# A change to a kernel

A Trainium2 kernel in Tile for eight cores. Each change is traced through the code before it is run; then its result is given, and at the end why.

## The inputs

From the reference program:

~~~python
D_MODEL = 1024
BATCH = 1
SEQ = 1024
DEPTH = 1
HEAD_DIM = 64
N_Q_HEADS = D_MODEL // HEAD_DIM
N_KV_HEADS = 2
GQA_GROUP = N_Q_HEADS // N_KV_HEADS
WINDOW = 128
ATTN_WIDTH = N_Q_HEADS * HEAD_DIM
KV_WIDTH = N_KV_HEADS * HEAD_DIM
N_BUCKETS = 32
MAX_DISTANCE = 128
SGU_WIDTH = D_MODEL
SGU_GROUPS = 8
SGU_GROUP_DIM = SGU_WIDTH // SGU_GROUPS
CHUNK = 128
N_BRANCHES = 2
EPS = 1e-6
NEG_INF = -1e30
SPLITS = (ATTN_WIDTH, KV_WIDTH, KV_WIDTH, ATTN_WIDTH, SGU_WIDTH, SGU_WIDTH, SGU_WIDTH, D_MODEL, D_MODEL)
IN_COLS = 2 * ATTN_WIDTH + 2 * KV_WIDTH + 3 * SGU_WIDTH + N_BRANCHES * D_MODEL
kernel_name = "hybrid_swa_sink_gmlp_gated_block"
_drawn_inputs = setup_float32
def setup_float32(seed: int = 0) -> dict:
    key = jax.random.key(0)
    ks = jax.random.split(key, 16)
    f32 = jnp.float32
    nrm = lambda k, shape, s: jax.random.normal(k, shape, f32) * s
    return {
        "x": nrm(ks[0], (BATCH, SEQ, D_MODEL), 1.0),
        "rel_bias": nrm(ks[1], (N_BUCKETS, N_Q_HEADS), 0.5),
        "pre_norm": 1.0 + nrm(ks[2], (DEPTH, D_MODEL), 0.05),
        "post_norm": 1.0 + nrm(ks[3], (DEPTH, D_MODEL), 0.05),
        "w_in": nrm(ks[4], (DEPTH, D_MODEL, IN_COLS), D_MODEL ** -0.5),
        "sinks": nrm(ks[5], (DEPTH, N_Q_HEADS), 0.5),
        "sgu_ln_g": 1.0 + nrm(ks[6], (DEPTH, SGU_WIDTH), 0.05),
        "sgu_ln_b": nrm(ks[7], (DEPTH, SGU_WIDTH), 0.02),
        "w_spatial": nrm(ks[8], (DEPTH, SGU_GROUPS, CHUNK, CHUNK), CHUNK ** -0.5),
        "b_spatial": 1.0 + nrm(ks[9], (DEPTH, SGU_GROUPS, CHUNK), 0.1),
        "w_branch_a": nrm(ks[10], (DEPTH, ATTN_WIDTH, D_MODEL), ATTN_WIDTH ** -0.5),
        "w_branch_b": nrm(ks[11], (DEPTH, SGU_WIDTH, D_MODEL), SGU_WIDTH ** -0.5),
        "w_out": nrm(ks[12], (DEPTH, D_MODEL, D_MODEL), D_MODEL ** -0.5),
    }
def setup_float32(seed=0):
    import zlib
    import numpy as np
    out = dict(_drawn_inputs(seed))
    spreads = {}
    factors = {'sinks': 8.0, 'sgu_ln_g': 2.929, 'sgu_ln_b': 7.314}
    for name, (base, spread) in spreads.items():
        noise = np.random.default_rng([zlib.crc32(name.encode()), seed]).standard_normal(out[name].shape)
        drawn = base * np.exp(spread * noise) if base else spread * noise
        out[name] = __import__('jax').numpy.asarray(drawn.astype(out[name].dtype))
    for name, factor in factors.items():
        out[name] = (out[name] * factor).astype(out[name].dtype)
    return out
def setup_inputs():
    return {k: jnp.asarray(v).astype(jnp.bfloat16) for k, v in setup_float32(0).items()}
~~~

## The kernel

This version passes the check below.

~~~python
import numpy as np
import ml_dtypes
import concourse.bass as bass
from concourse import mybir
from concourse.libnrt import (
    PhysicalAddress,
    get_dma_mask_from_physical,
    logical_to_physical_core_id,
)
BF = mybir.dt.bfloat16
F32 = mybir.dt.float32
ACT = mybir.ActivationFunctionType
ALU = mybir.AluOpType
EPS = 1e-6
NEG = -1e30
WINDOW = 128
N_BUCKETS = 32
MAX_DISTANCE = 128
ROWS = ("core_a", "core_b")
OFF_Q, OFF_K, OFF_V, OFF_GA, OFF_U, OFF_VB, OFF_GB, OFF_MA, OFF_MB = (
    0, 1024, 1152, 1280, 2304, 3328, 4352, 5376, 6400)
def input_shard_spec():
    return {
        "x": (None, ROWS, None),
        "rel_bias": (None, "hbm"),
        "sinks": (None, "hbm"),
        "sgu_ln_g": (None, "hbm"),
        "sgu_ln_b": (None, "hbm"),
        "w_spatial": (None, "hbm", None, None),
        "b_spatial": (None, "hbm", None),
        "w_branch_a": (None, None, "hbm"),
        "w_branch_b": (None, None, "hbm"),
    }
def _peer(arm, rank):
    base = arm.logical - arm.logical % 8
    phys = logical_to_physical_core_id(base + rank, arm.node_id_4)
    pa = PhysicalAddress.from_phys(phys, arm.node_id_4)
    return pa, get_dma_mask_from_physical(arm.pa.phys, phys)
def _mask_between(arm, src, dst):
    base = arm.logical - arm.logical % 8
    s = logical_to_physical_core_id(base + src, arm.node_id_4)
    d = logical_to_physical_core_id(base + dst, arm.node_id_4)
    return get_dma_mask_from_physical(s, d)
def _bucket(dist):
    max_exact = N_BUCKETS // 2
    large = max_exact + (np.log(np.maximum(dist, max_exact) / max_exact)
                         / np.log(MAX_DISTANCE / max_exact)
                         * (N_BUCKETS - max_exact)).astype(np.int32)
    large = np.minimum(large, N_BUCKETS - 1)
    return np.where(dist < max_exact, dist, large).astype(np.int32)
def _constants():
    bf = ml_dtypes.bfloat16
    t = np.arange(384)
    dist = 255 - t
    ok = (dist >= 0) & (dist < WINDOW)
    buck = _bucket(np.clip(dist, 0, None))
    onehot = np.zeros((33, 384), np.float32)
    onehot[buck[ok], t[ok]] = 1.0
    onehot[32, ~ok] = 1.0
    flags = np.zeros((8, 128), np.float32)
    flags[0:2] = NEG
    return onehot.astype(bf), flags
def kernel(tc, ins, outs):
    nc = tc.nc
    POOL, SP = mybir.EngineType.Pool, mybir.EngineType.SP
    PE, V, S, G = nc.tensor, nc.vector, nc.scalar, nc.gpsimd
    x, w_in, out = ins["x"], ins["w_in"], outs[0]
    onehot_np, flags_np = _constants()
    onehot_d = nc.inline_tensor(onehot_np, name="c_onehot")
    flags_d = nc.inline_tensor(flags_np, name="c_flags")
    scr = nc.dram_tensor("bias_scr", [8, 384], BF)
    pace_d = nc.dram_tensor("pace_scr", [16, 8], BF)
    pace_f = nc.dram_tensor("pace_scr_f", [16, 8], F32)
    tags = {"w_vb": "wA", "w_o": "wA", "w_q": "wB", "w_ba": "wB", "w_u": "wC", "w_mb": "wC"}
    with (
        tc.sbuf_pool(name="sb", bufs=1) as sb,
        tc.sbuf_pool(name="wk", bufs=2) as wk,
        tc.psum_pool(name="ps", bufs=8) as pp,
        tc.manual_schedule(),
    ):
        x_sb = sb.tile([128, 2, 1024], BF, name="x_sb")
        ident = sb.tile([128, 128], BF, name="ident")
        gTr = sb.tile([8, 128], BF, name="gTr")
        rel = sb.tile([128, 8], BF, name="rel")
        onehot = sb.tile([128, 384], BF, name="onehot")
        warm = sb.tile([128, 256], BF, name="warm")
        V.memset(warm[:], 0.0)
        V.memset(rel[:], 0.0)
        V.memset(rel[32:33, :], NEG)
        V.memset(onehot[:], 0.0)
        nc.sync.dma_start(out=x_sb[:, 0, 0:512], in_=x[0, 0:128, 0:512])
        nc.scalar.dma_start(out=x_sb[:, 0, 512:1024], in_=x[0, 0:128, 512:1024])
        nc.gpsimd.dma_start(out=gTr[:], in_=ins["pre_norm"][0, :].rearrange("(k p) -> k p", p=128))
        nc.scalar.dma_start(out=x_sb[:, 1, :], in_=x[0, 128:256, :])
        flip = sb.tile([128, 128], BF, name="flip")
        causal = sb.tile([128, 128], BF, name="causal")
        ones = sb.tile([128, 128], BF, name="ones")
        G.memset(ones[:], 1.0)
        G.affine_select(out=ident[:], in_=ones[:], pattern=[[1, 128]], base=0, channel_multiplier=-1,
                        compare_op=ALU.is_equal, fill=0.0)
        nc.gpsimd.dma_start(out=rel[0:32, :], in_=ins["rel_bias"][:, :])
        nc.gpsimd.dma_start(out=onehot[0:33, :], in_=onehot_d[:, :])
        G.affine_select(out=flip[:], in_=ones[:], pattern=[[1, 128]], base=-127, channel_multiplier=1,
                        compare_op=ALU.is_equal, fill=0.0)
        G.affine_select(out=causal[:], in_=ones[:], pattern=[[1, 128]], base=0, channel_multiplier=-1,
                        compare_op=ALU.is_ge, fill=0.0)
        pid = nc.sync.partition_id()
        half = nc.sync.snap(pid % 2)
        c512 = nc.sync.snap(half * 512)
        r512 = nc.sync.snap(512 - half * 512)
        w_src = w_in[0].rearrange("(k p) c -> p k c", p=128)
        def w_tile(name, width=512):
            return sb.tile([128, 8, width], BF, name=name, tag=tags.get(name, name))
        def load_k(t, off, chunks):
            n = 8 // chunks
            for i in range(chunks):
                nc.sync.dma_start(out=t[:, i * n:(i + 1) * n, :],
                                  in_=w_src[:, i * n:(i + 1) * n, bass.ds(half * 512 + off, 512)])
        def load_c(t, off, width=512, chunks=2, parts=None):
            n = width // chunks
            for i in parts or range(chunks):
                nc.sync.dma_start(out=t[:, :, i * n:(i + 1) * n],
                                  in_=w_src[:, :, bass.ds(half * width + off + i * n, n)])
        def load_rows(t, src):
            for j, off in ((0, c512), (1, r512)):
                nc.sync.dma_start(out=t[:, 4 * j:4 * j + 4, :],
                                  in_=src[0, bass.ds(off, 512), :].rearrange("(k p) c -> p k c", p=128))
        def load(name, shape, src, dtype=BF):
            t = sb.tile(shape, dtype, name=name)
            nc.sync.dma_start(out=t[:], in_=src)
            return t
        w_vb = w_tile("w_vb")
        load_k(w_vb, OFF_VB, 4)
        paces = []
        def pace(src):
            i = len(paces)
            paces.append(src)
            nc.sync.dma_start(out=(pace_f if src.dtype == F32 else pace_d)[i:i + 1, 0:src.shape[-1]], in_=src)
        w_ga, w_ma, w_bb = (w_tile(n) for n in ("w_ga", "w_ma", "w_bb"))
        brev = sb.tile([128, 8, 256], BF, name="brev")
        postg = sb.tile([128, 512], BF, name="postg")
        xr = sb.tile([128, 512], BF, name="xr")
        pgq = sb.tile([128, 256], BF, name="pgq")
        epst = sb.tile([128, 1], F32, name="epst")
        G.memset(epst[:], EPS)
        xr2 = sb.tile([128, 2, 256], BF, name="xr2")
        st_own = sb.tile([128, 2, 6], F32, name="st_own")
        st_rem = sb.tile([128, 2, 6], F32, name="st_rem")
        kv_own = sb.tile([128, 2, 192], BF, name="kv_own")
        kv_halo = sb.tile([128, 192], BF, name="kv_halo")
        V.memset(kv_halo[:], 0.0)
        gb_own = sb.tile([128, 4, 256], BF, name="gb_own")
        gb_rem = sb.tile([128, 4, 256], BF, name="gb_rem")
        ga_own = sb.tile([128, 4, 256], BF, name="ga_own")
        ga_rem = sb.tile([128, 4, 256], BF, name="ga_rem")
        blocks = ((0, 128), (128, 64), (192, 64))
        m_own = [sb.tile([128, 4, n] if i == 0 else [128, 2, 4, 32], BF, name=f"m_own{i}") for i, (_, n) in enumerate(blocks)]
        m_rem = [sb.tile([128, 4, n if i == 0 else 32], BF, name=f"m_rem{i}") for i, (_, n) in enumerate(blocks)]
        m_sel = [None] + [sb.tile([128, 4, 32], BF, name=f"m_sel{i}") for i in (1, 2)]
        ss_own = [sb.tile([128, 1], BF if i else F32, name=f"ss_own{i}") for i in range(3)]
        ss_rem = sb.tile([128, 1], F32, name="ss_rem")
        fin = [None] + [sb.tile([128, 256], BF, name=f"fin{i}") for i in (1, 2)]
        allr = [[sb.tile([128, 2, 1024], BF, name=f"allr0{h}") for h in range(2)]]
        for i in (1, 2):
            both = sb.tile([128, 2, 1024], BF, name=f"allr{i}")
            allr.append([both[64 * h:64 * h + 64] for h in range(2)])
        shared = [st_rem, kv_halo, gb_rem, ga_rem, *m_rem, ss_rem, *allr[0], *allr[1], *allr[2]]
        neghalf = sb.tile([128, 2], F32, name="neghalf")
        G.memset(neghalf[:], -0.5)
        scrap = sb.tile([128, 1], F32, name="scrap")
        def rsqrt_pool(dst, src, scale):
            G.tensor_scalar(dst, src, scale, EPS, ALU.mult, ALU.add)
            G.tensor_tensor(dst, dst, neghalf[:, 0:dst.shape[1]], ALU.pow)
        with tc.collective(replica_groups=[list(range(8))], shared_outs=[t[:] for t in shared], sems=10) as cc:
            s_kv, s_p, s_q, s_r, s_o = *cc.sems[0:4], cc.sems[4:10]
            s_st, s_gb, s_ga, s_s = s_p, s_q, s_r, s_q
            s_m = (s_p, s_p, s_r)
            def to_partner(dst, src, sem, first=None):
                for arm in tc.SwitchCoreId([POOL]):
                    if first:
                        first(arm)
                    pa, mask = _peer(arm, (arm.logical % 8) ^ 1)
                    cc.remote_dma(dst, src(1 - arm.logical % 2) if callable(src) else src, remote_sem=sem,
                                  pid=pa.pnc, routing_id=pa.rid, dma_engine_mask=mask)
                cc.wait_inc(sem, 16, acquire=[dst])
            S.activation(scrap[:], warm[:, 0:1], ACT.Gelu)
            wps = pp.tile([128, 512], F32, name="wps", tag="ps")
            for i in range(9):
                PE.matmul(wps[:, 0:256], lhsT=warm[:, 0:128], rhs=warm[:], start=True, stop=True)
            xT = sb.tile([128, 8, 256], BF, name="xT")
            ssq = sb.tile([128, 2], F32, name="ssq")
            rs = sb.tile([128, 2], F32, name="rs")
            diag = sb.tile([128, 2, 128], BF, name="diag")
            gT = sb.tile([128, 8], BF, name="gT")
            ext = sb.tile([8, 384], BF, name="ext")
            def bias_rows():
                eps_ = pp.tile([8, 384], F32, name="eps_", tag="ps")
                PE.matmul(eps_[:], lhsT=rel[:], rhs=onehot[:], start=True, stop=True)
                S.copy(ext[:], eps_[:])
            xps = {}
            for b in range(2):
                sq = wk.tile([128, 1024], BF, name="sq")
                S.activation(sq[:], x_sb[:, b, :], ACT.Square, accum_out=ssq[:, b:b + 1])
                for k4 in range(2):
                    ps = xps[k4, b] = pp.tile([128, 4, 128], BF, name="xps", tag="ps")
                    for k in range(4):
                        kk = 4 * k4 + k
                        PE.transpose(ps[:, k, :], x_sb[:, b, kk * 128:(kk + 1) * 128], ident[:])
                        if b == 0 and kk == 3:
                            gps = pp.tile([128, 8], BF, name="gps", tag="ps")
                            PE.transpose(gps[:], gTr[:], ident[0:8, 0:8])
                            V.tensor_copy(gT[:], gps[:])
            for b in range(2):
                for k4 in range(2):
                    V.tensor_tensor(xT[:, 4 * k4:4 * k4 + 4, b * 128:(b + 1) * 128], xps[k4, b][:],
                                    gT[:, 4 * k4:4 * k4 + 4].unsqueeze(2).to_broadcast([128, 4, 128]), ALU.mult)
            w_u = w_tile("w_u")
            w_kv = w_tile("w_kv", 128)
            w_q = w_tile("w_q")
            w_gb = w_tile("w_gb")
            for k in (0, 4):
                nc.sync.dma_start(out=w_u[:, k:k + 4, 0:256],
                                  in_=w_src[:, k:k + 4, bass.ds(half * 512 + OFF_U, 256)])
            for j, off in ((0, OFF_K), (1, OFF_V)):
                nc.sync.dma_start(out=w_kv[:, :, 64 * j:64 * j + 64], in_=w_src[:, :, bass.ds(half * 64 + off, 64)])
            rsqrt_pool(rs[:], ssq[:], 1.0 / 1024)
            for b in range(2):
                V.tensor_scalar(diag[:, b, :], ident[:], rs[:, b:b + 1], None, ALU.mult)
            rB = sb.tile([128, 256], BF, name="rB")
            hT = sb.tile([128, 8, 256], BF, name="hT")
            vps = [pp.tile([128, 512], F32, name="vps", tag="ps") for _ in range(2)]
            for k in range(0, 8, 2):
                for b in range(2):
                    for kk in (k, k + 1):
                        PE.matmul(vps[b][:], lhsT=xT[:, kk, b * 128:(b + 1) * 128], rhs=w_vb[:, kk, :],
                                  start=kk == 0, stop=kk == 7)
                    if k == 2 and b == 1:
                        bias_rows()
                    if k == 4 and b == 0:
                        rps = pp.tile([128, 256], F32, name="rps", tag="ps")
                        PE.matmul(rps[:], lhsT=ones[:], rhs=diag[:].rearrange("p b f -> p (b f)"),
                                  start=True, stop=True)
                        S.copy(rB[:], rps[:])
                        for k2 in range(0, 8, 2):
                            V.tensor_tensor(hT[:, k2:k2 + 2, :], xT[:, k2:k2 + 2, :],
                                            rB[:].unsqueeze(1).to_broadcast([128, 2, 256]), ALU.mult)
            nc.sync.dma_start(out=scr[:, :], in_=ext[:])
            load_c(w_q, OFF_Q, parts=(0,))
            for k in (0, 4):
                nc.sync.dma_start(out=w_u[:, k:k + 4, 256:512],
                                  in_=w_src[:, k:k + 4, bass.ds(half * 512 + OFF_U + 256, 256)])
            nc.sync.dma_start(out=brev[:], in_=bass.AP(scr, 0, [[1, 128], [384, 8], [1, 256]]))
            sinks = load("sinks", [128, 8], ins["sinks"][0, :].partition_broadcast(128))
            flag = load("flag", [128, 1], flags_d[bass.ds(pid, 1), :].rearrange("a p -> p a"), F32)
            vg = sb.tile([128, 2, 512], BF, name="vg")
            for b in range(2):
                S.activation(vg[:, b, :], vps[b][:], ACT.Gelu, scale=rs[:, b:b + 1])
                V.bn_stats(st_own[:, b, :], vg[:, b, :])
            def proj_pair(w, i, between=None):
                ps = pp.tile([128, 2, 256], F32, name="prj", tag="ps")
                for j in range(2):
                    c = 2 * i + j
                    for k in range(8):
                        PE.matmul(ps[:, j, :], lhsT=w[:, k, c * 128:(c + 1) * 128], rhs=hT[:, k, :],
                                  start=k == 0, stop=k == 7)
                    if j == 0 and between:
                        between()
                return ps
            to_partner(st_rem[:], st_own[:], s_st)
            def load_q1(k):
                nc.sync.dma_start(out=w_q[:, k:k + 4, 256:512],
                                  in_=w_src[:, k:k + 4, bass.ds(half * 512 + OFF_Q + 256, 256)])
            uT = sb.tile([128, 4, 256], BF, name="uT")
            def proj_u(i):
                ps = proj_pair(w_u, i)
                S.activation(uT[:, 2 * i:2 * i + 2, :], ps[:], ACT.Gelu)
            proj_u(0)
            kps = pp.tile([128, 256], F32, name="kps", tag="ps")
            for k in range(8):
                PE.matmul(kps[:], lhsT=w_kv[:, k, :], rhs=hT[:, k, :], start=k == 0, stop=k == 7)
            kvT = sb.tile([128, 2, 128], BF, name="kvT")
            S.copy(kvT[:], kps[:].rearrange("p (b f) -> p b f", b=2))
            for j in range(2):
                V.tensor_copy(kv_own[64 * j:64 * j + 64, :, 0:128], kps[0:64, :].rearrange("p (b f) -> p b f", b=2))
            vvps = pp.tile([128, 2, 128], BF, name="vvps", tag="ps")
            def turn_v():
                for b in range(2):
                    PE.transpose(vvps[:, b, :], kvT[:, b, :], ident[:])
                V.tensor_copy(kv_own[:, :, 128:192], vvps[:, :, 64:128])
            ps = proj_pair(w_q, 0, turn_v)
            load_q1(0)
            pace(kv_own[0:1, 1, 128:136])
            load_q1(4)
            lng = load("lng", [128, 512], ins["sgu_ln_g"][0, :].partition_broadcast(128))
            lnb = load("lnb", [128, 512], ins["sgu_ln_b"][0, :].partition_broadcast(128))
            load_c(w_ga, OFF_GA, parts=(0,))
            load_c(w_ga, OFF_GA, parts=(1,))
            for arm in tc.SwitchCoreId([POOL]):
                me = arm.logical % 8
                if me < 6:
                    pa, mask = _peer(arm, me + 2)
                    cc.remote_dma(kv_halo[:], kv_own[:, 1, :], remote_sem=s_kv, pid=pa.pnc, routing_id=pa.rid,
                                  dma_engine_mask=mask)
                if me >= 2:
                    cc.wait_inc(s_kv, bin(_mask_between(arm, me - 2, me)).count("1"), acquire=[kv_halo[:]])
            qT = sb.tile([128, 4, 256], BF, name="qT")
            S.activation(qT[:, 0:2, ::-1], ps[:], ACT.Copy, scale=0.125)
            wsp = load("wsp", [128, 4, 128], ins["w_spatial"][0].rearrange("g t s -> t g s"))
            bsrow = sb.tile([128, 2, 128], BF, name="bsrow")
            G.memset(bsrow[:], 0.0)
            for i in range(2):
                nc.sync.dma_start(out=bsrow[64 * i:64 * i + 1],
                                  in_=ins["b_spatial"][0, 2 * i:2 * i + 2, :].unsqueeze(0))
            load_c(w_gb, OFF_GB, parts=(0,))
            sinkf = sb.tile([128, 8], F32, name="sinkf")
            V.tensor_copy(sinkf[:], sinks[:])
            bias0 = sb.tile([128, 8, 256], BF, name="bias0")
            S.activation(bias0[:, :, 0:128], brev[:, :, 0:128], ACT.Identity, bias=flag[:])
            proj_u(1)
            S.activation(scrap[:], ones[:, 0:1], ACT.Exp)
            load_c(w_gb, OFF_GB, parts=(1,))
            mv = sb.tile([128, 2, 2], F32, name="mv")
            st = sb.tile([128, 2, 12], F32, name="st")
            V.tensor_copy(st[:, :, 0:6], st_own[:])
            V.tensor_copy(st[:, :, 6:12], st_rem[:])
            for b in range(2):
                V.bn_aggr(mv[:, b, :], st[:, b, :])
            lrs = sb.tile([128, 2], F32, name="lrs")
            rsqrt_pool(lrs[:], mv[:, :, 1], 1.0)
            vn = sb.tile([128, 2, 512], BF, name="vn")
            vc = sb.tile([128, 2, 512], BF, name="vc")
            G.tensor_copy(bias0[:, :, 128:256], brev[:, :, 128:256])
            for b in range(2):
                V.tensor_scalar(vc[:, b, :], vg[:, b, :], mv[:, b, 0:1], lrs[:, b:b + 1], ALU.subtract, ALU.mult)
            G.tensor_tensor(vc[:], vc[:], lng[:].unsqueeze(1).to_broadcast([128, 2, 512]), ALU.mult)
            G.tensor_tensor(vn[:], vc[:], lnb[:].unsqueeze(1).to_broadcast([128, 2, 512]), ALU.add)
            ug = sb.tile([128, 4, 256], BF, name="ug")
            sga = sb.tile([128, 4, 256], BF, name="sga")
            def gate_pe(w, i):
                ps = proj_pair(w, i)
                th = wk.tile([128, 2, 256], F32, name="th")
                return ps, th
            def gate_act(pair):
                S.activation(pair[1][:], pair[0][:], ACT.Tanh, scale=0.5)
            def gate_dve(pair, dst):
                V.scalar_tensor_tensor(dst, pair[1][:], 1.0, pair[0][:], ALU.add, ALU.mult)
            def gate_b_dve(pair, i):
                gt = wk.tile([128, 2, 256], BF, name="gt")
                gate_dve(pair, gt[:])
                V.tensor_tensor(ug[:, 2 * i:2 * i + 2, :], uT[:, 2 * i:2 * i + 2, :], gt[:], ALU.mult)
            scs = {}
            mx = sb.tile([128, 8, 2], F32, name="mx")
            nm = sb.tile([128, 8, 2], F32, name="nm")
            dn = sb.tile([128, 8, 2], F32, name="dn")
            es = sb.tile([128, 8, 2], F32, name="es")
            rr = sb.tile([128, 8, 2], F32, name="rr")
            probs = {}
            def scores(hp):
                pss = [pp.tile([128, 2, 256], F32, name="pss", tag="ps") for _ in range(2)]
                for n in (1, 0):
                    for kb in range(2):
                        for e in range(2):
                            lo = e * 64
                            if n == 0 and kb == 0:
                                rhs = kv_halo[lo:lo + 64, 0:128]
                            else:
                                rhs = kv_own[lo:lo + 64, n - 1 + kb, 0:128]
                            PE.matmul(pss[e][:, n, kb * 128:(kb + 1) * 128],
                                      lhsT=qT[lo:lo + 64, hp, (1 - n) * 128:(2 - n) * 128], rhs=rhs,
                                      start=True, stop=True)
                sc = scs[hp] = wk.tile([128, 2, 2, 256], F32, name="sc", bufs=3)
                return sc, pss
            def row_max(hp, sc, pss):
                hs = slice(2 * hp, 2 * hp + 2)
                for n in (1, 0):
                    for e in range(2):
                        h = 2 * hp + e
                        V.tensor_tensor_reduce(sc[:, e, n, :], pss[e][:, n, :], (bias0, brev)[n][:, h, :], 1.0,
                                               sinkf[:, h:h + 1], ALU.add, ALU.max, mx[:, h, n:n + 1])
                V.tensor_scalar(nm[:, hs, :], mx[:, hs, :], -1.0, None, ALU.mult)
                V.tensor_tensor(es[:, hs, :], nm[:, hs, :],
                                sinkf[:, hs].unsqueeze(2).to_broadcast([128, 2, 2]), ALU.add)
            def exps(hp):
                hs = slice(2 * hp, 2 * hp + 2)
                pr = probs[hp] = wk.tile([128, 4, 256], BF, name="pr")
                S.activation(es[:, hs, :], es[:, hs, :], ACT.Exp)
                for e in range(2):
                    h = 2 * hp + e
                    for n in range(2):
                        S.activation(pr[:, 2 * e + n, :], scs[hp][:, e, n, :], ACT.Exp,
                                     bias=nm[:, h, n:n + 1], accum_out=dn[:, h, n:n + 1])
            def normalise(hp):
                hs = slice(2 * hp, 2 * hp + 2)
                pr = probs[hp]
                pn = wk.tile([128, 4, 256], BF, name="pn")
                V.tensor_tensor(dn[:, hs, :], dn[:, hs, :], es[:, hs, :], ALU.add)
                V.reciprocal(rr[:, hs, :], dn[:, hs, :])
                for e in range(2):
                    for n in range(2):
                        V.tensor_scalar(pn[:, 2 * e + n, :], pr[:, 2 * e + n, :],
                                        rr[:, 2 * hp + e, n:n + 1], None, ALU.mult)
                probs[hp] = pn
            def transpose_p(hp):
                pT = wk.tile([128, 2, 2, 2, 2, 64], BF, name="pT")
                tps = [pp.tile([128, 2, 2, 2, 64], F32, name="tps", tag="ps") for _ in range(2)]
                for e in range(2):
                    for n in range(2):
                        for kb in range(2):
                            for j in range(2):
                                rows = slice(64 - 64 * j, 128 - 64 * j)
                                PE.matmul(tps[j][:, e, n, kb, :],
                                          lhsT=probs[hp][rows, 2 * e + n, kb * 128:(kb + 1) * 128],
                                          rhs=flip[rows, 64 * j:64 * j + 64], start=True, stop=True)
                for j in range(2):
                    S.copy(pT[:, j], tps[j][:])
                probs[hp] = pT
            def attend(hp):
                pT = probs[hp]
                ops_ = pp.tile([128, 256], F32, name="ops_", tag="ps")
                for n in range(2):
                    for kb in range(2):
                        vsrc = kv_halo[:, 128:192] if (n == 0 and kb == 0) else kv_own[:, n - 1 + kb, 128:192]
                        for e in range(2):
                            PE.matmul(ops_[e * 64:(e + 1) * 64, n * 128:(n + 1) * 128], lhsT=vsrc,
                                      rhs=pT[:, :, e, n, kb, :], start=kb == 0, stop=kb == 1)
                return lambda: V.tensor_tensor(ga_own[:, hp, :], ops_[:], sga[:, hp, :], ALU.mult)
            tA = sb.tile([128, 2, 4, 128], F32, name="tA")
            tB = sb.tile([128, 2, 4, 128], F32, name="tB")
            def merge_gate(w, t, b, between=None):
                ps = pp.tile([128, 4, 128], F32, name="mps", tag="ps")
                for c in range(4):
                    for k in range(8):
                        PE.matmul(ps[:, c, :], lhsT=w[:, k, c * 128:(c + 1) * 128],
                                  rhs=hT[:, k, b * 128:(b + 1) * 128], start=k == 0, stop=k == 7)
                    if c == 1 and between:
                        between()
                S.activation(t[:, b], ps[:], ACT.Tanh, scale=0.5)
            def half_sum(ps, w, src, r0, n, j, slots=(0, 1, 2, 3)):
                for c in range(4):
                    for k in range(4):
                        PE.matmul(ps[:, slots[c], :], lhsT=w[:, 4 * j + k, c * 128:(c + 1) * 128],
                                  rhs=src[:, k, r0:r0 + n], start=j == 0 and c == 0 and k == 0,
                                  stop=j == 1 and c == 3 and k == 3)
            def branch(w, own, rem, r0, n):
                ps = pp.tile([128, 4, n], F32, name="yps", tag="ps")
                half_sum(ps, w, own, r0, n, 0)
                half_sum(ps, w, rem, r0, n, 1)
                return ps
            def branch_b(i):
                r0, n = blocks[i]
                ls = slice(r0 % 128, r0 % 128 + n)
                ps = branch(w_bb, gb_own, gb_rem, r0, n)
                mb = wk.tile([128, 4, n], BF, name="mb", tag="mb")
                V.scalar_tensor_tensor(mb[:], tB[:, r0 // 128, :, ls], 1.0, ps[:], ALU.add, ALU.mult)
                return mb
            def branch_a(i, mb, first=None):
                r0, n = blocks[i]
                ls = slice(r0 % 128, r0 % 128 + n)
                ps = branch(w_ba, ga_own, ga_rem, r0, n)
                ma = wk.tile([128, 4, n], BF, name="ma", tag="ma")
                V.scalar_tensor_tensor(ma[:], tA[:, r0 // 128, :, ls], 1.0, ps[:], ALU.add, ALU.mult)
                if i == 0:
                    V.tensor_tensor(m_own[i][:], ma[:], mb[:], ALU.add)
                    to_partner(m_rem[i][:], m_own[i][:], s_m[i])
                else:
                    V.tensor_tensor(m_own[i][:], *(t[:].rearrange("p k (c r) -> p c k r", c=2) for t in (ma, mb)),
                                    ALU.add)
                    to_partner(m_rem[i][:], lambda c: m_own[i][:, c], s_m[i], first)
                    V.tensor_copy(m_sel[i][:].unsqueeze(1), m_own[i][:, bass.ds(half_v, 1)])
            ops = {}
            def square_sum(i, ps, width):
                sq = wk.tile([128, width], BF, name="osq", tag="osq")
                S.activation(sq[:], ps[:], ACT.Square, scale=0.25 / 32, accum_out=ss_own[i][:])
                to_partner(ss_rem[:], ss_own[i][:], s_s)
            def out_wide():
                ps = ops[0] = pp.tile([128, 512], F32, name="outps", tag="ps")
                for k in range(8):
                    src = m_own[0] if k < 4 else m_rem[0]
                    PE.matmul(ps[:], lhsT=src[:, k % 4, :], rhs=w_o[:, k, 0:512], start=k == 0, stop=k == 7)
                square_sum(0, ps, 512)
            def out_part(i, j):
                if j == 0:
                    ops[i] = pp.tile([128, 256], F32, name="outq", tag="ps")
                src = (m_sel, m_rem)[j][i]
                for k in range(4):
                    for q in range(4):
                        PE.matmul(ops[i][32 * q:32 * q + 32, :], lhsT=src[:, k, :],
                                  rhs=w_o[:, 4 * j + k, 256 * q:256 * q + 256],
                                  start=j == 0 and k == 0, stop=j == 1 and k == 3)
            def squares(i):
                sq = wk.tile([128, 256], BF, name="sq")
                with nc.allow_low_precision(reason="four bf16 partial sums, added in f32"):
                    S.activation(sq[:], ops[i][:], ACT.Square, scale=0.25 / 32, accum_out=ss_own[i][:])
            def total(i):
                tot = pp.tile([128, 1], F32, name="tot", tag="ps")
                PE.matmul(tot[:], lhsT=sel, rhs=ss_own[i][:], start=True, stop=True)
                return tot
            def finish_half(i, tot):
                og = wk.tile([128, 256], F32, name="ogq")
                V.scalar_tensor_tensor(og[:], ops[i][:], 0.25, pgq[:], ALU.mult, ALU.mult)
                sd = wk.tile([128, 1], F32, name="sd")
                S.activation(sd[:], tot[:], ACT.Sqrt, bias=epst[:])
                ors = wk.tile([128, 1], F32, name="ors")
                V.reciprocal(ors[:], sd[:])
                V.scalar_tensor_tensor(fin[i][:], og[:], ors[:], xr2[:, i - 1, :], ALU.mult, ALU.add)
            def finish_wide():
                og = wk.tile([128, 512], F32, name="og")
                V.scalar_tensor_tensor(og[:], ops[0][:], 0.25, postg[:], ALU.mult, ALU.mult)
                ors = wk.tile([128, 1], F32, name="ors0")
                se = wk.tile([128, 1], F32, name="se")
                G.tensor_scalar(se[:], ss_own[0][:], EPS, None, ALU.add)
                G.tensor_tensor(ors[:], se[:], ss_rem[:], ALU.add)
                G.tensor_tensor(ors[:], ors[:], neghalf[:, 0:1], ALU.pow)
                V.scalar_tensor_tensor(allr[0][0][:, 0, 0:512], og[:], ors[:], xr[:], ALU.mult, ALU.add)
            def send_wide(arm):
                me = arm.logical % 8
                if me:
                    pa, mask = _peer(arm, 0)
                    r, c = me >> 1, me & 1
                    cc.remote_dma(allr[0][r // 2][:, r % 2, c * 512:(c + 1) * 512], allr[0][0][:, 0, 0:512],
                                  remote_sem=s_o[r // 2],
                                  pid=pa.pnc, routing_id=pa.rid, dma_engine_mask=mask)
            def write_wide(r2):
                for arm in tc.SwitchCoreId([POOL, SP]):
                    if arm.logical % 8 == 0:
                        n = sum(bin(_mask_between(arm, s, 0)).count("1")
                                for s in range(max(1, 4 * r2), 4 * r2 + 4))
                        cc.wait_inc(s_o[r2], n, acquire=[allr[0][r2][:]])
                        nc.sync.dma_start(
                            out=out[0].rearrange("(r b p) f -> b p r f", b=2, p=128)[0, :, 2 * r2:2 * r2 + 2, :],
                            in_=allr[0][r2][:])
            def gather_halves():
                for arm in tc.SwitchCoreId([POOL]):
                    me = arm.logical % 8
                    if me == 0:
                        place_half(1, G)
                    else:
                        pa, mask = _peer(arm, 0)
                        for i in (1, 2):
                            for q in range(4):
                                col = 256 * (q ^ (2 * (me % 2)))
                                cc.remote_dma(allr[i][me // 4][32 * (me % 2):32 * (me % 2) + 32, me // 2 % 2, col:col + 256],
                                              fin[i][32 * q:32 * q + 32, :], remote_sem=s_o[2 * i + me // 4],
                                              pid=pa.pnc, routing_id=pa.rid, dma_engine_mask=mask)
            def place_half(i, engine):
                for q in range(4):
                    engine.tensor_copy(allr[i][0][0:32, 0, 256 * q:256 * q + 256], fin[i][32 * q:32 * q + 32, :])
            def write_half(i):
                for arm in tc.SwitchCoreId([POOL, SP]):
                    if arm.logical % 8 == 0:
                        dst = out[0].rearrange("(r b p) f -> b p r f", b=4, p=64)[i + 1]
                        for r2 in range(2):
                            n = sum(4 * bin(_mask_between(arm, s, 0)).count("1")
                                    for s in range(max(1, 4 * r2), 4 * r2 + 4))
                            cc.wait_inc(s_o[2 * i + r2], n, acquire=[allr[i][r2][:]])
                            nc.sync.dma_start(out=dst[:, 2 * r2:2 * r2 + 2], in_=allr[i][r2][:])
            def mix(after):
                mps = [pp.tile([128, 2, 2, 128], F32, name="mixps", tag="ps") for _ in range(2)]
                for i, ps in enumerate(mps):
                    rows = slice(64 * i, 64 * i + 64)
                    PE.matmul(ps[:], lhsT=ones[rows, :],
                              rhs=bsrow[rows].unsqueeze(2).to_broadcast([64, 2, 2, 128]), start=True, stop=False)
                for i, ps in enumerate(mps):
                    for j in range(2):
                        g = 2 * i + j
                        for n in range(2):
                            PE.matmul(ps[:, j, n, :], lhsT=vn[:, n, g * 128:(g + 1) * 128], rhs=wmT[:, g, :],
                                      start=False, stop=j == 1 and n == 1)
                for i, ps in enumerate(mps):
                    V.tensor_tensor(gb_own[:, 2 * i:2 * i + 2, :], ps[:].rearrange("p j n t -> p j (n t)"),
                                    ug[:, 2 * i:2 * i + 2, :], ALU.mult)
                after()
                to_partner(gb_rem[:], gb_own[:], s_gb)
            w_ba = w_tile("w_ba")
            w_mb = w_tile("w_mb")
            w_o = sb.tile([128, 8, 1024], BF, name="w_o")
            s0 = scores(0)
            s1 = scores(1)
            row_max(0, *s0)
            exps(0)
            row_max(1, *s1)
            psq = proj_pair(w_q, 1)
            ga0 = gate_pe(w_ga, 0)
            gate_act(ga0)
            load_c(w_mb, OFF_MB)
            exps(1)
            V.tensor_scalar(qT[:, 2:4, ::-1], psq[:], 0.125, None, ALU.mult)
            normalise(0)
            gate_dve(ga0, sga[:, 0:2, :])
            ga1 = gate_pe(w_ga, 1)
            gate_act(ga1)
            load_c(w_ma, OFF_MA)
            load_rows(w_bb, ins["w_branch_b"])
            s2 = scores(2)
            normalise(1)
            gate_dve(ga1, sga[:, 2:4, :])
            row_max(2, *s2)
            transpose_p(0)
            gb0 = gate_pe(w_gb, 0)
            gate_act(gb0)
            transpose_p(1)
            s3 = scores(3)
            wps2 = pp.tile([128, 4, 128], BF, name="wps2", tag="ps")
            for g in range(4):
                PE.transpose(wps2[:, g, :], wsp[:, g, :], ident[:])
            wmT = sb.tile([128, 4, 128], BF, name="wmT")
            V.tensor_tensor(wmT[:], wps2[:], causal[:].unsqueeze(1).to_broadcast([128, 4, 128]), ALU.mult)
            exps(2)
            row_max(3, *s3)
            normalise(2)
            gate_b_dve(gb0, 0)
            gb1 = gate_pe(w_gb, 1)
            load_rows(w_ba, ins["w_branch_a"])
            gate_act(gb1)
            exps(3)
            merge_gate(w_mb, tB, 0)
            attend(0)()
            gate1 = attend(1)
            normalise(3)
            gate_b_dve(gb1, 1)
            transpose_p(2)
            mix(gate1)
            merge_gate(w_ma, tA, 0, lambda: transpose_p(3))
            attend(2)()
            attend(3)()
            to_partner(ga_rem[:], ga_own[:], s_ga)
            pace(ga_own[0:1, 3, 0:8])
            for j, off in ((0, c512), (1, r512)):
                nc.sync.dma_start(out=w_o[:, 4 * j:4 * j + 4, 0:512], in_=ins["w_out"][
                    0, bass.ds(off, 512), bass.ds(c512, 512)].rearrange("(k p) c -> p k c", p=128))
            nc.sync.dma_start(out=postg[:], in_=ins["post_norm"][0, bass.ds(c512, 512)].partition_broadcast(128))
            nc.sync.dma_start(out=xr[:], in_=x[0, 0:128, bass.ds(c512, 512)])
            mb0 = branch_b(0)
            branch_a(0, mb0)
            pace(m_own[0][0:1, 0, 0:8])
            for j, off in ((0, c512), (1, r512)):
                nc.sync.dma_start(out=w_o[:, 4 * j:4 * j + 4, 512:1024], in_=ins["w_out"][
                    0, bass.ds(off, 512), bass.ds(r512, 512)].rearrange("(k p) c -> p k c", p=128))
            for q in range(4):
                col = (c512, r512)[q // 2] + 256 * (q % 2)
                nc.sync.dma_start(out=pgq[32 * q:32 * q + 32, :],
                                  in_=ins["post_norm"][0, bass.ds(col, 256)].partition_broadcast(32))
                nc.sync.dma_start(out=xr2[32 * q:32 * q + 32, :, :], in_=x[0, 128:256, bass.ds(col, 256)].rearrange(
                    "(i r) f -> r i f", i=2)[bass.ds(half * 32, 32)])
            merge_gate(w_mb, tB, 1)
            out_wide()
            pid_v = V.partition_id()
            half_v = V.snap(pid_v % 2)
            merge_gate(w_ma, tA, 1)
            sel = sb.tile([128, 4, 32], BF, name="sel")
            sel_f = sb.tile([128, 32], F32, name="sel_f")
            V.tensor_reduce(out=sel_f[:], in_=ident[:].rearrange("p (a j) -> p j a", a=4), op=ALU.add,
                            axis=mybir.AxisListType.X)
            V.tensor_copy(sel[:], sel_f[:].unsqueeze(1).to_broadcast([128, 4, 32]))
            sel = sel[:].rearrange("p a j -> p (a j)")
            S.activation(scrap[:], ones[:, 0:1], ACT.Sqrt)
            finish_wide()
            branch_a(1, branch_b(1), send_wide)
            branch_a(2, branch_b(2))
            pace(m_own[2][0:1, 0, 0, 0:8])
            write_wide(0)
            out_part(1, 0)
            out_part(1, 1)
            squares(1)
            write_wide(1)
            out_part(2, 0)
            t1 = total(1)
            finish_half(1, t1)
            out_part(2, 1)
            squares(2)
            t2 = total(2)
            finish_half(2, t2)
            gather_halves()
            place_half(2, V)
            write_half(1)
            write_half(2)
~~~

## The check

Each version is built for the chip and then run in the instruction-level simulator with its race detector on. The run must end, and the outputs must be finite and agree with the reference within bounds. A version can fail by a data race, a semaphore race, a deadlock, NaN or inf, wrong values, a read of memory that it has not written, or a refusal by the build. The simulator fills memory that was never written with NaN and refuses most reads of bytes that still belong to an earlier tile. Tile gives a tile its slot at its first write; tiles of one tag take their slots in the order in which the code first writes them, while other ready work may be reordered; a deadlock over slots is found when the kernel is built.

## Change 1, to the kernel above

~~~diff
--- before.py
+++ after.py
@@ -540,20 +540,22 @@
                             for q in range(4):
                                 col = 256 * (q ^ (2 * (me % 2)))
                                 cc.remote_dma(allr[i][me // 4][32 * (me % 2):32 * (me % 2) + 32, me // 2 % 2, col:col + 256],
-                                              fin[i][32 * q:32 * q + 32, :], remote_sem=s_o[2 * i + me // 4],
+                                              fin[i][32 * q:32 * q + 32, :], remote_sem=s_r if i == 1 and me == 1 else s_o[2 * i + me // 4],
                                               pid=pa.pnc, routing_id=pa.rid, dma_engine_mask=mask)
             def place_half(i, engine):
                 for q in range(4):
                     engine.tensor_copy(allr[i][0][0:32, 0, 256 * q:256 * q + 256], fin[i][32 * q:32 * q + 32, :])
-            def write_half(i):
+            def write_halves():
                 for arm in tc.SwitchCoreId([POOL, SP]):
                     if arm.logical % 8 == 0:
-                        dst = out[0].rearrange("(r b p) f -> b p r f", b=4, p=64)[i + 1]
-                        for r2 in range(2):
+                        for i, r0, r1, sem in ((1, 0, 1, s_r), (1, 1, 2, s_o[2]), (1, 2, 4, s_o[3]),
+                                               (2, 0, 2, s_o[4]), (2, 2, 4, s_o[5])):
                             n = sum(4 * bin(_mask_between(arm, s, 0)).count("1")
-                                    for s in range(max(1, 4 * r2), 4 * r2 + 4))
-                            cc.wait_inc(s_o[2 * i + r2], n, acquire=[allr[i][r2][:]])
-                            nc.sync.dma_start(out=dst[:, 2 * r2:2 * r2 + 2], in_=allr[i][r2][:])
+                                    for s in range(max(1, 2 * r0), 2 * r1))
+                            src = allr[i][r0 // 2][:, r0 % 2:r0 % 2 + r1 - r0]
+                            cc.wait_inc(sem, n, acquire=[src])
+                            dst = out[0].rearrange("(r b p) f -> b p r f", b=4, p=64)[i + 1]
+                            nc.sync.dma_start(out=dst[:, r0:r1], in_=src)
             def mix(after):
                 mps = [pp.tile([128, 2, 2, 128], F32, name="mixps", tag="ps") for _ in range(2)]
                 for i, ps in enumerate(mps):
@@ -672,5 +674,4 @@
             finish_half(2, t2)
             gather_halves()
             place_half(2, V)
-            write_half(1)
-            write_half(2)
+            write_halves()
~~~

### Trace

1. The hunks in order.
- `gather_halves`: `remote_sem` becomes `s_r` for `i == 1 and me == 1`, otherwise `s_o[2 * i + me // 4]` as before. Data and destination slices are unchanged.
- `write_half(i)` becomes `write_halves()`: one `SwitchCoreId([POOL, SP])` with five waits and five output DMAs. It touches `allr[1]`, `allr[2]`, `s_r`, `s_o[2]` to `s_o[5]` and `out`.
- The tail: two calls become one, still after `place_half(2, V)`.

2. Semaphore names. `s_kv, s_p, s_q, s_r, s_o = *cc.sems[0:4], cc.sems[4:10]` makes `s_r` `cc.sems[3]`. It already has users: `s_ga` is `s_r`, and `s_m = (s_p, s_p, s_r)` puts the third merge exchange on it. On core 0, `s_r` now has three events from core 1: `ga_rem`, `m_rem[2]` and the four `fin[1]` quarters.

3. Wait counts on core 0, with b standing for the set bits of each mask.
- Row (1, 0, 1, `s_r`): `range(max(1, 0), 2)` is core 1, so 4·b1. Core 1 sends four DMAs with `i == 1`, all on `s_r`.
- Row (1, 1, 2, `s_o[2]`): `range(2, 4)` is cores 2 and 3. For them `me // 4` is 0, so they use `s_o[2]`, and core 1 no longer does.
- Row (1, 2, 4, `s_o[3]`): `range(4, 8)`, with `me // 4` equal to 1.
- Row (2, 0, 2, `s_o[4]`): `range(1, 4)` is cores 1, 2 and 3. Core 1 has `i == 2` here, so it stays on `s_o[4]`.
- Row (2, 2, 4, `s_o[5]`): `range(4, 8)`.

Every sender is counted exactly once, so no total is short.

4. Shapes. `allr[i][r0 // 2]` is a `[64, 2, 1024]` view. Row one gives `[:, 0:1]`, row two `[:, 1:2]`, row three `[:, 0:2]` of the upper half, and the last two take full halves. `dst[:, r0:r1]` has 64 partitions by r1 − r0 by 1024, which matches each time. Together the rows cover r = 0..3 for both values of `i`, without overlap.

5. Do the sources hold data before they are read? For r = 0, core 0's 32 rows come from `place_half(1, G)` or `place_half(2, V)`. Core 1's rows 32 to 63 come from its DMAs: `col = 256 * (q ^ 2)` for q = 0..3 visits 512, 768, 0, 256, which is all 1024 columns. The r = 1 row is filled by cores 2 and 3. Each wait's `acquire=[src]` names what the following DMA reads, so the bytes are covered once the wait really stands for them.

6. Can an increment on `s_r` be taken by the wrong wait? On core 0 the Pool stream has, in `branch_a(2, ...)`, `to_partner(m_rem[i][:], lambda c: m_own[i][:, c], s_m[i], first)`. That sends to core 1 and then runs `cc.wait_inc(sem, 16, acquire=[dst])` on `s_r`. Later `write_halves` waits on `s_r` again for 4·b1. For the first wait to mean `m_rem[2]`, core 1 must not add its `fin[1]` counts before either core 0 has passed that wait or its own `m_own[2]` counts have landed.

7. What holds core 1's `fin[1]` send back? Its Pool stream is: send `m_own[2]`, wait on its own `s_r` for core 0's `m_own[2]`, then `gather_halves`. The `fin[1]` data depends on `out_part(1, ...)`, `squares(1)`, `total(1)` and `finish_half(1, t1)`, which use `m_sel[1]`, `m_rem[1]` and local sums. The last thing core 1 hears from core 0 is therefore core 0's `m_own[2]`, which core 0 issues before its own wait on `s_r`. It proves that core 0 has sent, and that core 0 has passed its `m_rem[1]` wait. It does not prove that core 0 has passed the `m_rem[2]` wait.

8. Is there a later message from core 0 to core 1? After `branch_a(2, branch_b(2))` come `pace`, `write_wide`, `out_part`, `squares`, `total`, `finish_half` and `gather_halves`. `squares` contains no `to_partner`, unlike `square_sum`. On core 0 `gather_halves` only does `place_half(1, G)`. No acknowledgement exists.

9. Does issue order on core 1 close it? `m_own[2]` is issued before `fin[1]`, but both are DMAs and both raise core 0's `s_r`. The Trainium skill, on DMA, says that two DMAs in flight sharing one semaphore can let a wait pass before the earlier one has fully landed, because the later one's early engine completions fill the count; it also says two DMAs through one engine are not ordered. The printed code has no wait on core 1 for the landing of its own `m_own[2]` at core 0; its `wait_inc` counts the opposite direction. So 16 on core 0 can be made of some `m_own[2]` counts plus some `fin[1]` counts. Even on a run where `m_own[2]` lands first, the added counts remain unordered with core 0's wait.

10. Do the older reuses have the same hole? Each is separated by a round.
- `s_p` from statistics to `m_rem[0]`: core 1's merge needs `gb_rem`, which core 0's Pool sends after core 0's statistics wait.
- `s_p` from `m_rem[0]` to `m_rem[1]`: the `ss_rem` exchange stands between them.
- `s_r` from `ga_rem` to `m_rem[2]`: `m_rem[0]`, `ss_rem` and `m_rem[1]` stand between them.
- `m_rem[1]` and `m_rem[2]`, which are adjacent, use `s_p` and `s_r`.

The new pair `m_rem[2]` then `fin[1]` is adjacent on one semaphore, with no round between.

11. Deadlock? Core 0 waits in the order `s_r`, `s_o[2]`, `s_o[3]`, `s_o[4]`, `s_o[5]`. The senders do not wait for core 0's output writes, so no cycle appears. Total counts on `s_r` suffice for both waits.

12. Weighing. Counts, shapes and coverage close. The fault is `s_r` carrying core 1's `fin[1]` increments while core 0's `m_rem[2]` wait on `s_r` may still be pending. An early read of `m_rem[2]` would be a consequence; the unordered increment exists on every schedule and should be reported first. The forecast is a semaphore race.

Verdict before the run: it fails with a semaphore race (chance of passing: 6 in 100).

### Result

The version failed with a semaphore race.

~~~text
concourse.bass_interp.WorkerRaceCondition: Worker process crashed during simulation: 1 (exit code 1)
Worker 1 raised bass_rust.SemaphoreRace: PE (I-11717) waits for semaphore $104 collective_3_88 >= 32, which can be met by core 1 (I-5479) (incremented it to 32) and also by core 1 (I-6375) (incremented it to 96): on hardware the wait may pass after either.
~~~

## Trying a fix

Steps 7 to 9 hold. Semaphore $104 is `s_r`: 32 completes core 1's `m_own[2]` send (I-5479); 96 adds four 16-count `fin[1]` sends (I-6375), and core 0's PE read of `m_rem[2]` awaits 32. `s_q` suits instead: core 0 reads `ss_rem` before sending `m_own[1]`, which `fin[1]` needs.

~~~diff
--- before.py
+++ after.py
@@ -541,5 +541,5 @@
                                 col = 256 * (q ^ (2 * (me % 2)))
                                 cc.remote_dma(allr[i][me // 4][32 * (me % 2):32 * (me % 2) + 32, me // 2 % 2, col:col + 256],
-                                              fin[i][32 * q:32 * q + 32, :], remote_sem=s_r if i == 1 and me == 1 else s_o[2 * i + me // 4],
+                                              fin[i][32 * q:32 * q + 32, :], remote_sem=s_q if i == 1 and me == 1 else s_o[2 * i + me // 4],
                                               pid=pa.pnc, routing_id=pa.rid, dma_engine_mask=mask)
             def place_half(i, engine):
@@ -549,5 +549,5 @@
                 for arm in tc.SwitchCoreId([POOL, SP]):
                     if arm.logical % 8 == 0:
-                        for i, r0, r1, sem in ((1, 0, 1, s_r), (1, 1, 2, s_o[2]), (1, 2, 4, s_o[3]),
+                        for i, r0, r1, sem in ((1, 0, 1, s_q), (1, 1, 2, s_o[2]), (1, 2, 4, s_o[3]),
                                                (2, 0, 2, s_o[4]), (2, 2, 4, s_o[5])):
                             n = sum(4 * bin(_mask_between(arm, s, 0)).count("1")
~~~

On core 0 the PE wait for `gb_rem` and the Pool wait for `ss_rem` both precede the send of `m_own[1]`, and core 1 must read that as `m_rem[1]` before `fin[1]` exists. The new counts on `s_q` therefore follow both older waits. Totals and shapes stay as in the change. The remaining risk is the padding of `s_q` on the other seven cores, or a second fault in the split waits; both look small. Chance of passing: 88 in 100.

The patched version passed the check.

The run confirms that `s_q` can carry the `fin[1]` sends; the patched version was not run on a chip. The patch cures the fault, adds no wait and keeps the split into five output writes. The two hunks pass together; neither was tested alone. "Steps 7 to 9 hold" is too wide: in step 7 `cc.wait_inc` executes nothing, and core 0's `m_own[2]` does not show that its `m_rem[1]` read has passed.

## Why change 1 failed

The detector reports a remote increment that a wait does not count, and that is ordered neither after that wait nor after the increments which the wait counts, whether it lands before or after the wait that it can meet. Core 1's `fin[1]` increments on `s_r` are ordered neither after core 0's PE wait for 32 nor after the `m_own[2]` increments which that wait counts. Before the change `fin[1]` counted on `s_o[2]`, away from `m_rem[2]`.

On a chip, core 1 issues `m_own[2]` first and `fin[1]` after matmuls, squares and a root; an early pass would need an engine to lag through all of it (not run). Neither code nor message shows harm.

The trace in hindsight. The forecast was right. Steps 8 and 9 decided it: no message from core 0 separates `m_rem[2]` from `fin[1]`, and core 1 does not wait for its `m_own[2]` to land.

Step 6, "Pool stream has ... `cc.wait_inc`": false; it executes nothing, and the message shows the PE waiting. Step 7, "wait on its own `s_r`": false for the same reason. Step 7, "The last thing core 1 hears from core 0 is therefore core 0's `m_own[2]`": false for the `fin[1]` send, since the latest message it needs is `m_own[1]`. Step 7, "core 0 has passed its `m_rem[1]` wait": false; that read is in `out_part(1, 1)`, after `branch_a(2, ...)`, and Pool's send does not wait for it. Step 10 lists `m_rem[1]` between `ga_rem` and `m_rem[2]`: false as an ordering, because core 1's `m_own[2]` does not need `m_rem[1]`; the `m_rem[0]` and `ss_rem` rounds order that pair.

The message settles b1 as 16: 96 - 32 = 64.

To carry over. When a remote send is moved onto a semaphore already in use, find the instruction on the receiver that reads the previous use's buffer, and check that the sender's new send depends on a message the receiver sends after that read, or that it is ordered after the landing of the increments which that read counts. Either order is enough.
